# A change to a kernel

A Trainium2 kernel in raw Bass. Each change is traced through the code before it is run; then its result is given, and at the end why.

## The inputs

From the reference program:

~~~python
D_MODEL = 1024
BATCH = 1
SEQ = 512
DEPTH = 1
D_MIX = D_MODEL
D_MLSTM = D_MIX // 2
D_POOL = D_MIX - D_MLSTM
N_MLSTM_HEADS = 4
HEAD_DIM = D_MLSTM // N_MLSTM_HEADS
POOL_WINDOWS = (2, 4, 8, 16)
N_POOL_GROUPS = len(POOL_WINDOWS)
POOL_GROUP_DIM = D_POOL // N_POOL_GROUPS
N_DIRS = 2
N_GATE_COLS = N_DIRS * 2 * N_MLSTM_HEADS
D_IN_PROJ = 4 * D_MLSTM + N_GATE_COLS + D_POOL
D_FF = 4 * D_MODEL
CHUNK = 128
EPS = 1e-6
SSD_EXPAND = 2
D_INNER = SSD_EXPAND * D_MODEL
SSD_HEAD_DIM = 64
SSD_HEADS = D_INNER // SSD_HEAD_DIM
SSD_GROUPS = 4
SSD_HEADS_PER_GROUP = SSD_HEADS // SSD_GROUPS
SSD_STATE = 128
SSD_CONV = 4
SSD_CHUNK = 128
SSD_CONV_DIM = D_INNER + 2 * SSD_GROUPS * SSD_STATE
MLA_HEADS = 16
MLA_Q_LORA = 256
MLA_KV_LORA = 128
MLA_NOPE = 64
MLA_ROPE = 32
MLA_QK_DIM = MLA_NOPE + MLA_ROPE
MLA_V_DIM = 64
MLA_WIDTH = MLA_HEADS * MLA_V_DIM
ROPE_THETA = 10000.0
ATTN_Q_BLOCK = 128
D_FF_2 = 2816
FFN_CONV = 3
NORM_EPS = 1e-6
OFF_Z = D_INNER
def setup_inputs(seed=0):
    out = dict(first_inputs(seed))
    for name, value in second_inputs(seed + 1).items():
        if name != "x":
            out[name + "_2"] = value
    return out
def setup_inputs(seed=0):
    import zlib
    import numpy as np
    out = dict(_drawn_inputs(seed))
    spreads = {}
    factors = {'b_igate': 8.0,
     'g_head': 4.433,
     'norm_mix_g_2': 3.298,
     'conv_ssd_b_2': 4.123,
     'ssd_norm_g_2': 19.63,
     'q_a_norm_g_2': 8.0,
     'kv_a_norm_g_2': 8.0,
     'q_norm_g_2': 8.0,
     'k_norm_g_2': 8.0,
     'gate_b_2': 8.0,
     'norm_ffn_g_2': 11.54,
     'conv_ffn_b_2': 12.9,
     'd_skip_2': 42.096}
    for name, (base, spread) in spreads.items():
        noise = np.random.default_rng([zlib.crc32(name.encode()), seed]).standard_normal(out[name].shape)
        drawn = base * np.exp(spread * noise) if base else spread * noise
        out[name] = __import__('jax').numpy.asarray(drawn.astype(out[name].dtype))
    for name, factor in factors.items():
        out[name] = (out[name] * factor).astype(out[name].dtype)
    return out
~~~

## The kernel

This version passes the check below. Parts that the changes do not touch are left out, as marked.

~~~python
import numpy as np
import concourse.bass as bass
import concourse.mybir as mybir
P = 128
S = 512
D = 1024
KT = D // P
TOK = S // P
EPS = 1e-6
H1, DH = 4, 128
G1 = 36
WINDOWS = (2, 4, 8, 16)
SSD_H, SSD_P, SSD_G, XS_T, BC_T, TAPS = 32, 64, 4, 16, 8, 4
QH, QK, NOPE, ROPE, VD = 16, 96, 64, 32, 64
HU = 8
UP_T, TAPS_F = 22, 3
PAD = 8
SLAB = 16 * P
SLOTS = 3
# ... lines 20 to 37 left out
SLAB0, SLABS, FREED, PLACE, _freed, _freed_wide = {}, {}, {}, [], 0, 2
for _name, _whole, _first, _n in PLAN:
    SLAB0[_name], SLABS[_name] = len(PLACE), _n
    PLACE += range(STORED[_whole] + _first, STORED[_whole] + _first + _n)
    if _name in WIDE:
        FREED[_name], _freed_wide = _freed_wide, _freed_wide + _n
    elif _name not in OWN_BANKS:
        FREED[_name], _freed = _freed, _freed + 2 * _n
# ... lines 46 to 56 left out
def build(nc, x_d, slabs_d, ada_d, cols_d, gate_w_d, pool_w_d, consts_d, inv_d, rope_d, qkg_d, out_d):
# ... lines 58 to 60 left out
    K = 1024
    def at(name, shape, dt, offset):
        return nc.alloc_sbuf_tensor_at(name, [P] + shape, dt, offset=base + offset)
    x = at("x", [KT, S], f32, 0)
    raw = at("raw", [SLOTS, SLAB], f32, 16 * K)
    w_lo = at("w_lo", [SLOTS, SLAB], f32r, 16 * K)
    w_hi = at("w_hi", [SLOTS, SLAB], f32r, 40 * K)
    h = at("h", [2 * KT, S], f32r, 64 * K)
    h_hi, h_lo = h[:, 0:KT, :], h[:, KT:, :]
    A = 96 * K
# ... lines 71 to 95 left out
    ada_chunk = [at(f"ada_chunk_{n}", [2048], f32, place) for n, place in enumerate(ADA_AT)]
    ada_sum = [at(f"ada_sum_{n}", [2048], f32, place) for n, place in enumerate((SUM1, SUM2))]
# ... lines 98 to 129 left out
    h3_hi, h3_lo = h3[:, 0:KT, :], h3[:, KT:, :]
    u4 = at("u4", [2 * KT, S], f32r, A + 32 * K)
    u4_hi, u4_lo = u4[:, 0:KT, :], u4[:, KT:, :]
    xbc = at("xbc", [XS_T + BC_T, S], f32, A)
    qa = at("qa", [3, S], f32, A + 48 * K)
    mz = at("mz", [S], f32, A + 54 * K)
    xdt = at("xdt", [TOK, SSD_H * SSD_P], f32, 64 * K)
    cpad = at("cpad", [2, S + 4], f32, 0)
    cacc = at("cacc", [2, S], f32, 4 * K + 256)
    sm = at("sm", [1280], f32, A + 88 * K)
    p2 = [at(f"p2_{n}", [1280], f32, off) for n, off in enumerate((A + 93 * K, A + 98 * K, 0, 5 * K))]
    drow = at("drow", [4, S], f32, A + 88 * K)
# ... lines 142 to 153 stand in the diff
    ys_hi = at("ys_hi", [XS_T, S], f32r, 64 * K)
    ys_lo = at("ys_lo", [XS_T, S], f32r, A)
    mix = at("mix", [8, S], f32, A + 32 * K)
    gm = at("gm", [8, S], f32, A + 88 * K)
    q2 = at("q2", [QH, S], f32, A + 56 * K)
# ... lines 159 to 162 left out
    tt = [at(f"tt_{n}", [HU, QK], f32, place) for n, place in enumerate((A + 48 * K, A + 51 * K, 80 * K))]
    tsq = [at(f"tsq_{n}", [HU, QK], f32, place) for n, place in enumerate((12 * K, 83 * K))]
# ... lines 165 to 176 left out
    p3 = [at(f"p3_{n}", [1280], f32, place) for n, place in enumerate((80 * K, A + 48 * K))]
# ... lines 178 to 188 left out
    banks = [nc.alloc_psum_tensor(f"bank{n}", [P, S], f32) for n in range(8)]
    sems = {}
    def sem(name):
        if name not in sems:
            sems[name] = nc.alloc_semaphore(name)
        return sems[name]
    def col(name, n=0, first=0, rows=P):
        return cols[first:first + rows, bass.ds(COLS[name] + n, 1)]
# ... lines 197 to 203 left out
        def tell(self, ins, name, value):
            ins.then_inc(sem(name), 1)
            self.eng.wait_ge(sem(name), value)
# ... lines 207 to 238 left out
    sum_banks, z_banks = [banks[n] for n in (3, 4)], [banks[n] for n in (0, 5)]
# ... lines 240 to 242 left out
    def unit_product(eng, n):
        if n % 4 == 3 and n != 11:
            eng.wait_ge(sem("tile_done"), 2 * (UQ_AT + (UKV_AT,))[min(n // 4, 2)] + 2)
# ... lines 246 to 250 left out
    with block:
        @block.sync
        def _(sp):
# ... lines 254 to 258 left out
            for n in range(N_SLABS):
# ... lines 260 to 268 left out
                if n == SLAB0["xbc"] + 1:
                    sp.wait_ge(sem("bank_free_wide"), FREED["ff2b"] + KT)
                    sp.dma_start(spill_x, x[:]).then_inc(sem("x_spilled"), 16)
                if n >= SLOTS:
                    sp.wait_ge(sem("tile_done"), 2 * (n - SLOTS) + 2)
# ... lines 274 to 278 left out
                if n == UKV_AT:
                    sp.dma_start(raw[:, n % SLOTS, :].rearrange("p (c e) -> p c e", c=2),
                                 slabs_d[PLACE[n]:PLACE[n] + 2, :, 0:SLAB // 2].rearrange("c p e -> p c e"))\
                      .then_inc(sem(f"raw_in{n % SLOTS}"), 16)
                else:
                    sp.dma_start(raw[:, n % SLOTS, 0:width(n)], slabs_d[PLACE[n], :, 0:width(n)])\
                      .then_inc(sem(f"raw_in{n % SLOTS}"), 16)
# ... lines 286 to 290 left out
        def _(act):
            do = Steps(act, "act_step")
            n_sq, n_root = 0, 0
            def fn(out, in_, f, **kw):
                return act.activation(out, in_, f, **kw)
            def tile_ready(name, t):
                act.wait_ge(sem("tile_done"), 2 * SLAB0[name] + t + 1)
            def free(ins, name, t):
                do.tell(ins, "bank_free", FREED[name] + t + 1)
            def weight_head(n):
                act.wait_ge(sem(f"raw_in{n % SLOTS}"), 16 * (n // SLOTS) + 16)
                if n >= SLOTS:
                    act.wait_ge(sem("tile_done"), 2 * (n - SLOTS) + 2)
# ... lines 304 to 451 left out
            for half, name in enumerate(("ff1a", "ff1b")):
                for t in range(16):
# ... lines 454 to 456 left out
                    free(fn(relu[:, t % 2, :], banks[t % 2][:], ACT.Relu), name, t)
                    if t % 2:
                        weight_head(SLAB0[name] + t // 2 + 2)
                for n in range(8):
                    weight_head(SLAB0[name.replace("1", "2")] + n + 2)
                    if name == "ff1b":
                        unscaled_head(3, n, h_hi, gain[:, n:n + 1], ("bank_free_wide", FREED["ff2b"]))
# ... lines 464 to 466 left out
            weight_head(SLAB0["xbc"])
            heads(3, place=h3_hi)
            root_copy(2)
            act.wait_ge(sem("bank_free"), FREED["misc"] + 2)
            for t in (2, 3):
                tile_ready("misc", t)
                free(fn(qa[:, t, :] if t < 3 else mz[:], banks[t % 2][:], ACT.Copy), "misc", t)
            weight_head(SLAB0["xbc"] + 1)
# ... lines 475 to 477 left out
            def latent_roots():
                act.wait_ge(sem("latent_mean"), 2)
                for n, width in enumerate((2 * P, P)):
                    do.tell(fn(rs_l[:, n, :], latent_banks[n][:], ACT.Sqrt, scale=D / width, bias=eps), "latent_root", n + 1)
# ... lines 482 to 484 left out
            do(fn(small[0:32, 1:2], col("a_log", 0, 0, 32), ACT.Exp))
            do.tell(fn(drow[0:32, 3, :], drow[0:32, 2, :], ACT.Ln), "dt_ln", 1)
            act.wait_ge(sem("cpad_zeroed"), 1)
            def conv_in(n):
                tile_ready("xbc", n)
                if n >= 2:
                    act.wait_ge(sem("conv_done"), n - 1)
                do(fn(cpad[:, n % 2, TAPS - 1:TAPS - 1 + S], banks[n % 2][:], ACT.Copy))
                free(fn(cacc[:, n % 2, :], banks[n % 2][:], ACT.Identity, scale=col("conv_w", TAPS * n + TAPS - 1), bias=col("conv_b", n)),
                     "xbc", n)
                if n % 2:
                    weight_head(SLAB0["xbc"] + n // 2 + 2)
            def conv_out(n):
                act.wait_ge(sem("conv_done"), n + 1)
                do.tell(fn(xbc[:, n, :], cacc[:, n % 2, :], ACT.Silu), "xbc_ready", n + 1)
            conv_in(0)
            for n in range(XS_T + BC_T):
                if n + 1 < XS_T + BC_T:
                    conv_in(n + 1)
                conv_out(n)
                if n == 5:
                    latent_roots()
                if n == 3:
# ... lines 508 to 521 stand in the diff
                if hd >= 4:
                    act.wait_ge(sem("pv2_done"), TOK * (hd // 2 - 1))
                for j, lo, hi, used in paired(0):
                    if j < TOK - 1:
                        ins = fn(e2[:, used + P:used + hi - lo], sum_banks[hd % 2][:, lo + P:hi], ACT.Exp, bias=shift[:, j, :])
                        if j < TOK - 2:
# ... lines 528 to 530 left out
                for j, lo, hi, used in paired(0):
                    ins = fn(e2[:, used:used + P], clipped[:, hd % 2, lo:lo + P], ACT.Exp, bias=shift[:, j, :])
                    if j != TOK - 2:
                        do(ins)
                    else:
                        do.tell(ins, "e2_made", hd + 1)
# ... lines 537 to 552 stand in the diff
                free(fn(mix[:, t, :] if t < 8 else gm[:, t - 8, :], banks[t % 2][:], ACT.Sigmoid, bias=col("gate_b", t)),
                     "gates", t)
                if t % 2:
                    weight_head(SLAB0["gates"] + t // 2 + 2)
            act.dma_start(rope[:], rope_d).then_inc(sem("rope_in"), 16)
            act.dma_start(qk_g[:], qkg_d).then_inc(sem("rope_in"), 16)
            weight_head(SSD_AT[1] + 1)
            act.wait_ge(sem("gain_turned"), 1)
            do.tell(fn(nope_gain[0:NOPE, :], banks[5][0:NOPE, 0:1], ACT.Copy), "gain_ready", 1)
# ... lines 562 to 564 left out
            def query_in(n):
# ... lines 566 to 569 left out
                do.tell(fn(tt[n % 2][:, :, 0:NOPE], by_head(first, NOPE), ACT.Copy), "unit_taken", n + 1)
# ... lines 571 to 578 left out
            def value_in(n):
                c, tok = n // 4 - 2, n % 4
                do.tell(fn(v2[:, tok, S * c:S * c + S], unit_banks[n % 2][1][:], ACT.Copy), "unit_taken", n + 1)
            def unit_out(n):
                queries, c, tok = n < 8, n // 4 % 2, n % 4
                act.wait_ge(sem("heads_turned"), n + 1)
                for half in range(2):
                    h0 = 8 * c + 4 * half
                    ins = fn((q2 if queries else k2)[0:QK, h0:h0 + 4, P * tok:P * tok + P],
                             turned_banks(n)[half][0:QK, :].rearrange("p (h t) -> p h t", h=4), ACT.Copy,
                             scale=nope_gain if queries else 1.0)
# ... lines 590 to 593 left out
            def unit_root(n):
                act.wait_ge(sem("unit_summed"), n + 1)
                do.tell(fn(stat[:, n % 2, 1, :], stat[:, n % 2, 0, :], ACT.Sqrt, scale=1.0 / QK, bias=eps), "unit_root", n - 7)
            for first, slab in ((0, SSD_AT[3]), (4, SSD_AT[5])):
# ... lines 598 to 607 left out
                if first:
                    act.wait_ge(sem("unit_summed"), 8)
                    do.tell(fn(q_root[:], q_sum[:], ACT.Sqrt, scale=1.0 / QK, bias=eps), "q_root", 1)
# ... lines 611 to 615 left out
            act.wait_ge(sem("tile_done"), 2 * SSD_AT[7] + 2)
# ... lines 617 to 630 left out
            for step in range(QH + 1):
                if step < QH:
# ... lines 633 to 635 left out
                    for i, lo, hi, used in spans(1):
                        act.wait_ge(sem("max_made"), TOK * hd + i + 1)
                        do.tell(fn(p3[hd % 2][:, used:used + hi], banks[i][:, 0:hi], ACT.Exp,
                                   scale=q_scale[:, TOK * (hd // HU) + i, hd % HU:hd % HU + 1],
                                   bias=mx[:, hd % 2, 1, i:i + 1], accum_out=mx[:, hd % 2, 2, i:i + 1]),
                                "p3_made", TOK * hd + i + 1)
                if step:
                    hd = step - 1
                    place = pt[hd % 2]
# ... lines 645 to 661 left out
            act.wait_ge(sem("bank_free"), FREED["upa"] + 2)
# ... lines 663 to 678 left out
        def _(dve):
            do = Steps(dve, "dve_step")
            n_root = 0
            def free(ins, name, t, which="bank_free"):
                do.tell(ins, which, FREED[name] + t + 1)
            def weight_tail(n):
                dve.wait_ge(sem("w_head"), n + 1)
                part = slice(0, width(n))
                do.tell(dve.tensor_tensor(w_lo[:, n % SLOTS, part], raw[:, n % SLOTS, part], w_hi[:, n % SLOTS, part].bitcast(f32),
                                          ALU.subtract), "w_split", n + 1)
            def split(hi, lo, src):
                do(dve.tensor_copy(hi, src))
                return dve.tensor_tensor(lo, src, hi.bitcast(f32), ALU.subtract)
# ... lines 692 to 699 left out
            def add_to_x(name, gate=None, wide=False, total=0, between=None, weighted=None, unscaled=None):
                for m in range(KT):
# ... lines 702 to 704 left out
                    dve.wait_ge(sem("tile_done"), 2 * s + (2 if wide else m % 2 + 1))
                    bank = banks[(2 if wide else 0) + m % 2]
                    if gate is None:
                        ins = dve.tensor_tensor(x[:, m, :], bank[:], x[:, m, :], ALU.add)
                    else:
                        ins = dve.scalar_tensor_tensor(x[:, m, :], bank[:], mod[:, gate + m:gate + m + 1], x[:, m, :],
                                                       ALU.mult, ALU.add)
                    free(ins, name, m, "bank_free_wide" if wide else "bank_free")
                    if total:
# ... lines 714 to 718 left out
                        else:
                            do(dve.tensor_tensor(square, x[:, m, :], x[:, m, :], ALU.mult))
                            if weighted is not None:
                                ins = dve.scalar_tensor_tensor(t0[:], square, weighted[:, m:m + 1], t0[:], ALU.mult, ALU.add)
# ... lines 723 to 726 left out
                            ins = dve.tensor_tensor(acc, acc, square, ALU.add)
# ... lines 728 to 739 left out
            def add_chunk(n):
# ... lines 741 to 744 left out
                else:
                    ins = dve.scalar_tensor_tensor(acc, ada_chunk[n][:], c_act[:, n % KT:n % KT + 1], acc, ALU.mult, ALU.add)
# ... lines 747 to 757 left out
            def modulated(stage, scale, shift=None, place=(h_hi, h_lo), slab=None):
# ... lines 759 to 773 left out
                for k in range(KT):
# ... lines 775 to 778 left out
                    if shift is None:
                        ins = dve.tensor_tensor(place[1][:, k, :], src, head, ALU.subtract)
                    else:
                        ins = dve.scalar_tensor_tensor(place[1][:, k, :], src, mod[:, shift + k:shift + k + 1], head,
# ... lines 783 to 846 left out
            def weighted(n):
                head, back = n // 2, n % 2
                place = p1[:, back, :]
# ... lines 850 to 857 left out
            def normalised(n):
# ... lines 859 to 868 left out
                for t in range(TOK):
                    out, num, scale = hm[:, t, head, :], halves[t // 2][:, t % 2, 0:DH], den_col[:, back, t:t + 1]
                    if back:
                        ins = dve.scalar_tensor_tensor(out, num, scale, out, ALU.mult, ALU.add)
# ... lines 873 to 904 left out
            for head in range(H1):
                scale = head_scale[:, TOK * head:TOK * head + TOK].unsqueeze(2).to_broadcast([P, TOK, DH])
# ... lines 907 to 941 left out
            do(dve.tensor_scalar(square_gain, square_gain, EPS, None, ALU.add))
            for half, (up, down) in enumerate((("ff1a", "ff2a"), ("ff1b", "ff2b"))):
                for t in range(16):
                    dve.wait_ge(sem("bank_free"), FREED[up] + t + 1)
                    do.tell(dve.tensor_tensor(asq[:], relu[:, t % 2, :], relu[:, t % 2, :], ALU.mult), "relu_used",
                            16 * half + t + 1)
                    do.tell(split(a_hi[:, t, :], a_lo[:, t, :], asq[:]), "a_ready", 16 * half + t + 1)
                    if t % 2:
                        weight_tail(SLAB0[up] + t // 2 + 2)
                add_to_x(down, GT2, wide=True, total=2 * half, weighted=square_gain if half else None,
                         unscaled=(3, h_hi, h_lo, lambda m: twice[:, m:m + 1]) if half else None)
            modulated(3, lambda k: twice[:, k:k + 1], place=(h3_hi, h3_lo), slab=SLAB0["misc"])
            def first_tiles(name, places):
                dve.wait_ge(sem("tile_done"), 2 * SLAB0[name] + 2)
                dve.wait_ge(sem("root_copied"), n_root - 2)
                for t in range(2):
                    free(dve.tensor_tensor(places[t], first_banks[t][:], rs[:], ALU.mult), name, t)
            first_tiles("misc", [qa[:, t, :] for t in range(2)])
            weight_tail(SLAB0["xbc"] + 1)
            dve.wait_ge(sem("bank_free"), FREED["misc"] + 4)
            d0, d1, d2, d3 = (drow[0:32, n, :] for n in range(4))
            do(dve.tensor_scalar(d0, mz[0:32, :], col("dt_bias", 0, 0, 32), None, ALU.add))
            do.tell(dve.scalar_tensor_tensor(d1, d0, -1.0, d0, ALU.mult, ALU.min), "dt_negabs", 1)
            dve.wait_ge(sem("dt_exp"), 1)
            do.tell(dve.tensor_scalar(d2, d1, 1.0, None, ALU.add), "dt_onep", 1)
            do(dve.scalar_tensor_tensor(d1, d2, -1.0, d1, ALU.add, ALU.subtract))
# ... lines 968 to 970 left out
            do(dve.tensor_tensor(d3, d3, d1, ALU.subtract))
            do(dve.scalar_tensor_tensor(d0, d0, 0.0, d3, ALU.max, ALU.add))
            do(dve.tensor_scalar(d1, d0, small[0:32, 1:2], -1.0, ALU.mult, ALU.mult))
            do(dve.memset(d2, 1.0))
            do(dve.tensor_tensor_scan(acum[0:32, :], d2, d1, 0.0, ALU.mult, ALU.add))
            dve.wait_ge(sem("acum_zeroed"), 1)
            do(dve.tensor_copy(acum_parts[0:32, :], acum[0:32, :]))
            do(dve.tensor_tensor(acum_parts[32:64, :], acum[0:32, :], acum_parts[0:32, :].bitcast(f32), ALU.subtract))
            do.tell(dve.tensor_scalar(d3, acum[0:32, :], -1.0, None, ALU.mult), "dt_rows", 1)
            def latent(n, first, last):
                dve.wait_ge(sem("latent_root"), n + 1)
                do(dve.reciprocal(rs_l[:, n, :], rs_l[:, n, :]))
                for k in range(first, last):
                    do(dve.scalar_tensor_tensor(qa[:, k, :], qa[:, k, :], col("qa_g", k), rs_l[:, n, :], ALU.mult, ALU.mult))
            def dt_weighted(n):
                quad, tok = n // 4, n % 4
                dve.wait_ge(sem("xs_turned"), n + 1)
                scale = dt_col[:, tok, 8 * quad:8 * quad + 8].unsqueeze(2).to_broadcast([P, 8, SSD_P])
                do.tell(dve.tensor_tensor(xdt[:, tok, S * quad:S * quad + S].rearrange("p (h e) -> p h e", h=8),
                                          banks[2 + n % 2][:].rearrange("p (h e) -> p h e", h=8), scale, ALU.mult),
                        "xdt_made", n + 1)
            for n in range(XS_T + BC_T):
                dve.wait_ge(sem("bank_free"), FREED["xbc"] + n + 1)
                acc, pad = cacc[:, n % 2, :], cpad[:, n % 2, :]
                for tap in range(TAPS - 1):
                    ins = dve.scalar_tensor_tensor(acc, pad[:, tap:tap + S], col("conv_w", TAPS * n + tap), acc,
                                                   ALU.mult, ALU.add)
                    if tap < TAPS - 2:
# ... lines 999 to 1005 stand in the diff
                if n == 13:
                    latent(1, 2, 3)
                if n == 5:
                    dve.wait_ge(sem("dt_col_ready"), 1)
                if n % 2 and 5 <= n < 21:
                    for unit in (n - 5, n - 4):
# ... lines 1012 to 1030 stand in the diff
                    bank, first = score_place(j)
                    dve.wait_ge(sem("s2_done"), 2 * g + (1 if j == 2 else 2))
                    ins = dve.tensor_copy(sm[:, used:used + hi - lo], banks[bank][:, first:first + hi - lo])
                    if j >= 2:
                        do.tell(ins, "s2_taken", 2 * g + j - 1)
                    else:
                        do(ins)
                two, two_more = diagonals(sm, 0)
                keep = keep_up.unsqueeze(1).to_broadcast([P, 2, P])
                do(dve.tensor_tensor(two, two, keep, ALU.mult))
                do(dve.tensor_tensor(two_more, two_more, keep, ALU.mult))
            def weighted_scores(hd):
                dve.wait_ge(sem("e2_made"), hd + 1)
# ... lines 1044 to 1074 stand in the diff
                do.tell(split(qn_hi[:, k, :], qn_lo[:, k, :], qa[:, k, :]), "qn_made", 1 + (k + 1) % 3)
            dve.wait_ge(sem("rope_in"), 32)
            half = ROPE // 2
            cos, sin = rope[:, 0, :, :], rope[:, 1, :, :]
            def gains(keys):
                return (qk_g[:, keys, first:first + half].unsqueeze(1).to_broadcast([P, TOK, half]) for first in (NOPE, NOPE + half))
# ... lines 1081 to 1083 left out
            for keys, table in ((1, k_rope), (0, q_rope)):
# ... lines 1085 to 1089 left out
                if keys:
# ... lines 1091 to 1093 left out
                    do(dve.tensor_reduce(k_sum, squared, AX.X, ALU.add))
# ... lines 1095 to 1097 left out
                    do(dve.tensor_tensor(kr_col[:], table[:, 0, :, :], table[:, 1, :, :], ALU.add))
            def mixed_ssd(m):
                dve.wait_ge(sem("tile_done"), 2 * SSD_AT[m] + 2)
                do.tell(dve.tensor_tensor(mix[:, m, :], mix[:, m, :], banks[2 + m % 2][:], ALU.mult), "bank_free_wide",
                        FREED["ssd_a"] + m + 1)
            def unit_sums(n):
                tok = n % 4
                dve.wait_ge(sem("unit_squared"), n + 1)
                if n < 8:
                    do.tell(dve.tensor_reduce(q_sum[:, n, :], tsq[0][:], AX.X, ALU.add), "unit_summed", n + 1)
                else:
                    do(dve.tensor_reduce(stat[:, n % 2, 0, :], tsq[n % 2][:, :, 0:NOPE], AX.X, ALU.add))
                    do.tell(dve.tensor_scalar(stat[:, n % 2, 0, :], stat[:, n % 2, 0, :], k_sum[:, tok:tok + 1], None, ALU.add),
                            "unit_summed", n + 1)
            def keys_scaled(n):
                tok, scale, place = n % 4, stat[:, n % 2, 2, :], tt[(n - 8) % 3]
                dve.wait_ge(sem("unit_root"), n - 7)
                do(dve.reciprocal(scale, stat[:, n % 2, 1, :]))
                dve.wait_ge(sem("heads_turned"), 8 if n < 11 else n - 2)
                do(dve.tensor_tensor(place[:, :, 0:NOPE], unit_banks[n % 2][0][:].rearrange("p (h e) -> p h e", h=HU),
                                     scale.unsqueeze(2).to_broadcast([P, HU, NOPE]), ALU.mult))
                do.tell(dve.tensor_tensor(place[:, :, NOPE:QK], kr_col[:, tok, :].unsqueeze(1).to_broadcast([P, HU, ROPE]),
                                          scale.unsqueeze(2).to_broadcast([P, HU, ROPE]), ALU.mult), "heads_scaled", n + 1)
            def queries_roped(n):
# ... lines 1122 to 1126 left out
                place = tt[n % 2][:, :, NOPE:QK]
                along, across = (q_rope[:, s, tok, :].unsqueeze(1).to_broadcast([P, HU, ROPE]) for s in range(2))
                do(dve.tensor_tensor(place, raw_rope, along, ALU.mult))
                do(dve.tensor_tensor(turned[:, :, 0:half], raw_rope[:, :, half:], across[:, :, 0:half], ALU.mult))
                do(dve.tensor_tensor(turned[:, :, half:], raw_rope[:, :, 0:half], across[:, :, half:], ALU.mult))
                do.tell(dve.tensor_tensor(place, place, turned[:], ALU.add), "heads_scaled", n + 1)
# ... lines 1133 to 1183 left out
            for m in range(8):
                dve.wait_ge(sem("tile_done"), 2 * SLAB0["mla"] + m + 1)
# ... lines 1186 to 1193 left out
                if m in (4, 5, 6, 7):
                    for k in range(2 * m - 8, 2 * m - 6):
                        do(dve.scalar_tensor_tensor(x[:, k, :], x[:, k, :], col("g_final", k), root_bank[:], ALU.mult, ALU.mult))
            do.tell(dve.memset(mean[:], 1.0 / D), "mean_set", 2)
            do(dve.memset(fpad[:], 0.0))
            add_to_x("wo", total=3, unscaled=(4, u4_hi, u4_lo, lambda m: col("g_ffn2", m)))
            modulated(4, lambda k: col("g_ffn2", k), slab=SLAB0["upa"])
            first_tiles("upa", [fpad[:, m, TAPS_F - 1:TAPS_F - 1 + S] for m in range(2)])
            for up, pairs in (("upa", range(16)), ("upb", range(16, UP_T))):
                for pair in pairs:
                    place = pair - pairs[0]
                    if pair:
                        weight_tail(SLAB0[up] + place + 2)
                    for m in range(2):
                        dve.wait_ge(sem("bank_free"), FREED[up] + 2 * place + m + 1)
                        tile = 2 * pair + m
                        acc, pad = facc[:, m, :], fpad[:, m, :]
                        if pair == 0:
                            do(dve.tensor_scalar(acc, pad[:, TAPS_F - 1:TAPS_F - 1 + S], col("convf_w", TAPS_F * tile + TAPS_F - 1),
                                                 col("convf_b", tile), ALU.mult, ALU.add))
                        for tap in range(TAPS_F - 1):
                            ins = dve.scalar_tensor_tensor(acc, pad[:, tap:tap + S], col("convf_w", TAPS_F * tile + tap),
                                                           acc, ALU.mult, ALU.add)
# ... lines 1217 to 1222 left out
                    do.tell(split(a_hi[:, place, :], a_lo[:, place, :], fa[:]), "fa_made", pair + 1)
                if up == "upa":
                    add_to_x("downa", wide=True)
            for m in range(KT):
                dve.wait_ge(sem("tile_done"), 2 * SLAB0["downb"] + m + 1)
                free(dve.tensor_tensor(x[:, m, :], banks[m % 2][:], x[:, m, :], ALU.add), "downb", m)
                do.tell(dve.tensor_copy(small[:, 2:3], small[:, 0:1]), "x_final", m + 1)
                if m in (1, 3):
                    weight_tail(SLAB0["downb"] + m // 2 + 2)
        @block.gpsimd
        def _(pool):
# ... lines 1234 to 1239 left out
            for g, size in enumerate(WINDOWS):
                pool.wait_ge(sem("bank_free"), FREED["u"] + g + 1)
                do(pool.tensor_tensor(win[:, 0, 1:UW], u[:, g, 0:UW - 1], u[:, g, 1:UW], ALU.add))
                w, reach, margin = 0, 1, 1
                while 2 * reach < size:
                    a0, a1 = margin + reach, UW - margin - reach
                    do(pool.tensor_tensor(win[:, 1 - w, a0:a1], win[:, w, a0 - reach:a1 - reach],
                                          win[:, w, a0 + reach:a1 + reach], ALU.add))
                    margin, w, reach = margin + reach, 1 - w, 2 * reach
                do(pool.tensor_tensor(mixed1[:, g, :], win[:, w, PAD:PAD + S], inv[:, g, :], ALU.mult))
                do.tell(pool.tensor_tensor(mixed1[:, g, :], mixed1[:, g, :], u[:, g, PAD:PAD + S], ALU.subtract), "pooled", g + 1)
            pool.wait_ge(sem("total_ready"), 1)
            do.tell(pool.memset(acum_parts[:].bitcast(f32), 0.0), "acum_zeroed", 1)
            pool.wait_ge(sem("x_spilled"), 16)
# ... lines 1254 to 1265 stand in the diff
                    total = group_total(pair // 4)
                    do.tell(pool.tensor_tensor(total, total, group_square(pair), ALU.add), "square_added", pair - pair // 4)
            for hd in range(QH):
                for i, lo, hi, used in spans(1):
                    if i % 2 == 0:
# ... lines 1271 to 1274 left out
        def _(pe):
            n_sq = 0
            def three(out, w, a, start, stop):
                pe.matmul(out, w[0], a[0], start=start, stop=False)
                pe.matmul(out, w[0], a[1], start=False, stop=False)
                return pe.matmul(out, w[1], a[0], start=False, stop=stop)
            def weights(slab, tile, n=1):
                part = slice(P * tile, P * (tile + n))
                return w_hi[:, slab % SLOTS, part], w_lo[:, slab % SLOTS, part]
            def product(name, hi, lo, kt=KT, slabs=None, stage=None, between=None, made=None):
                wide = name in WIDE
                bank0, which = (2, "bank_free_wide") if wide else (0, "bank_free")
                for n in range(SLABS[name]) if slabs is None else slabs:
                    slab = SLAB0[name] + n
                    if n == 1 and between is not None:
                        between()
                    pe.wait_ge(sem("w_split"), slab + 1)
                    if n == 0 and stage is not None:
                        if FREED[name]:
                            pe.wait_ge(sem("bank_free"), FREED[name])
                        for k in range(KT):
                            pe.wait_ge(sem("h_ready"), KT * (stage - 1) + k + 1)
                            for m in range(2):
                                last = three(banks[m][:], weights(slab, KT * m + k), (hi[:, k, :], lo[:, k, :]), k == 0,
                                             k == KT - 1)
                                if k == KT - 1:
                                    last.then_inc(sem("tile_done"), 1)
                        continue
                    for m in range(1 if wide else 2):
                        t = n if wide else 2 * n + m
                        if FREED[name] + t > 1:
                            pe.wait_ge(sem(which), FREED[name] + t - 1)
                        for k in range(kt):
                            if t == 0 and made is not None:
                                pe.wait_ge(sem(made[0]), made[1] + k + 1)
                            last = three(banks[bank0 + t % 2][:], weights(slab, (16 if wide else KT) * m + k),
                                         (hi[:, k, :], lo[:, k, :]), k == 0, k == kt - 1)
                        last.then_inc(sem("tile_done"), 2 if wide else 1)
# ... lines 1313 to 1330 left out
            def product_from_unscaled(name, u, h, stage, totals):
                slab = SLAB0[name]
                pe.wait_ge(sem("w_split"), slab + 1)
# ... lines 1334 to 1341 left out
                last.then_inc(sem("tile_done"), 2)
                pe.wait_ge(sem("w_split"), slab + 2)
                pe.wait_ge(sem("bank_free"), FREED[name])
                for k in range(KT):
                    pe.wait_ge(sem("h_ready"), KT * (stage - 1) + k + 1)
                    for m in range(2):
                        last = three(banks[m][:], weights(slab + 1, KT * m + k), (h[0][:, k, :], h[1][:, k, :]), k == 0, k == KT - 1)
                        if k == KT - 1:
                            last.then_inc(sem("tile_done"), 1)
# ... lines 1351 to 1370 left out
            def tile(name, t):
                slab, m = SLAB0[name] + t // 2, t % 2
                pe.wait_ge(sem("w_split"), slab + 1)
                pe.wait_ge(sem("bank_free"), FREED[name] + t - 1)
                for k in range(KT):
                    last = three(banks[m][:], weights(slab, KT * m + k), (h_hi[:, k, :], h_lo[:, k, :]), k == 0, k == KT - 1)
                last.then_inc(sem("tile_done"), 1)
            def value_tile(name, m):
                slab = SLAB0[name]
                pe.wait_ge(sem("w_split"), slab + 1)
                pe.wait_ge(sem("bank_free"), FREED[name] + m - 1)
# ... lines 1382 to 1386 left out
                last.then_inc(sem("tile_done"), 1)
# ... lines 1388 to 1397 left out
            pe.wait_ge(sem("w_split"), 1)
            for k in range(KT):
                pe.wait_ge(sem("h_ready"), k + 1)
                gates = three(banks[5][:], (gw_hi[:, k, :], gw_lo[:, k, :]), (h_hi[:, k, :], h_lo[:, k, :]), k == 0, k == KT - 1)
                if k == KT - 1:
                    gates.then_inc(sem("gates_done"), 1)
                for m in range(2):
                    last = three(banks[m][:], weights(0, KT * m + k), (h_hi[:, k, :], h_lo[:, k, :]), k == 0, k == KT - 1)
                    if k == KT - 1:
                        last.then_inc(sem("tile_done"), 1)
# ... lines 1408 to 1448 left out
            pe.wait_ge(sem("bank_free"), FREED["v_0"] + 2)
            broadcast(0)
            pass_scores(0)
            for n in range(2 * H1):
# ... lines 1453 to 1460 left out
                if n + 1 < 2 * H1:
                    if n + 1 == 4:
                        pe.wait_ge(sem("bank_free"), FREED["k_1"] + 2)
# ... lines 1464 to 1482 left out
            for n in range(4):
                slab = SLAB0["out"] + n
                pe.wait_ge(sem("w_split"), slab + 1)
# ... lines 1486 to 1489 left out
                if n == 0:
                    pe.wait_ge(sem("bank_free"), FREED["out"])
                    for k in (4, 5, 6, 7, 0, 1, 2, 3):
                        (hi, lo), at_k = mixed(k)
                        pe.wait_ge(sem("pool_split" if k >= 4 else "y_split"), at_k + 1)
                        for m in range(2):
                            last = three(banks[m][:], weights(slab, KT * m + k), (hi[:, at_k, :], lo[:, at_k, :]), k == 4, k == 3)
                            if k == 3:
                                last.then_inc(sem("tile_done"), 1)
# ... lines 1499 to 1503 left out
                for m in range(2):
                    pe.wait_ge(sem("bank_free"), FREED["out"] + 2 * n + m - 1)
# ... lines 1506 to 1508 left out
                    last.then_inc(sem("tile_done"), 1)
            total_square(1)
            spread_root(1)
            for half in "ab":
                product("ff1" + half, h_hi, h_lo, stage=2 if half == "a" else None)
                product("ff2" + half, a_hi, a_lo, 16, made=("a_ready", 0 if half == "a" else 16))
# ... lines 1515 to 1519 left out
            product_from_unscaled("misc", (h_hi, h_lo), (h3_hi, h3_lo), 3, two_totals)
            def latent_means():
                pe.wait_ge(sem("latent_squares"), 3)
                for n, tiles in enumerate(((0, 1), (2,))):
# ... lines 1524 to 1526 left out
            def turn_inputs(n):
# ... lines 1528 to 1531 left out
                for m in range(4):
                    last = pe.transpose(banks[2 + n % 2][:, P * m:P * m + P], xbc[:, 4 * quad + m, P * tok:P * tok + P], ident)
                last.then_inc(sem("xs_turned"), 1)
            for slab in range(SLABS["xbc"]):
                product("xbc", h3_hi, h3_lo, slabs=(slab,), between=latent_means)
# ... lines 1537 to 1548 left out
            def running_sums(hd):
                if hd >= 2:
                    pe.wait_ge(sem("row_used"), hd - 1)
                pe.matmul(sum_banks[hd % 2][:], pick[:, hd:hd + 1].to_broadcast([P, P]), acum_parts[:], start=True, stop=True)\
                  .then_inc(sem("bc2_done"), 1)
            def group_scores(g):
                pe.wait_ge(sem("xbc_ready"), XS_T + SSD_G + g + 1)
                for j, lo, hi, used in sorted(spans(0), key=lambda block_row: block_row[0] != 2):
                    if g == 0 and j == 0:
                        pe.wait_ge(sem("bank_free"), FREED["xbc"] + XS_T + BC_T)
# ... lines 1559 to 1561 left out
                    last = pe.matmul(banks[bank][:, first:first + hi - lo], xbc[:, XS_T + g, P * j:P * j + P],
                                     xbc[:, XS_T + SSD_G + g, lo:hi], start=True, stop=True)
                    if j >= 2:
                        last.then_inc(sem("s2_done"), 1)
            def z_tile(pair):
                slab, m = SLAB0["z"] + pair // 2, pair % 2
                pe.wait_ge(sem("w_split"), slab + 1)
                if pair != 1:
                    pe.wait_ge(sem("bank_free"), FREED["z"] + pair - 1)
# ... lines 1571 to 1576 stand in the diff
                    pe.wait_ge(sem("ys_made"), pair)
                for nth, (j, lo, hi, used) in enumerate(paired(0)):
                    for half in range(2):
                        hd = 2 * pair + half
                        last = pe.matmul(banks[6][64 * half:64 * half + 64, lo:hi],
                                         xdt[:, j, SSD_P * hd:SSD_P * hd + SSD_P], p2[hd % 4][:, used:used + hi - lo],
                                         start=nth == 0, stop=nth == TOK - 1)
                    last.then_inc(sem("pv2_done"), 1)
            for hd in range(2):
# ... lines 1586 to 1600 stand in the diff
            def group_means(groups):
# ... lines 1602 to 1612 stand in the diff
                  .then_inc(sem("gain_turned"), 1)
            def unit(n):
                queries, tok, c = n < 8, slice(P * (n % 4), P * (n % 4) + P), n // 4 % 2
                slab = UQ_AT[c] if queries else UKV_AT
                slot = slab % SLOTS
                pe.wait_ge(sem("w_split"), slab + 1)
                pe.wait_ge(sem("qn_made"), 3 if queries else 1)
                if n == 0:
                    pe.wait_ge(sem("bank_free"), FREED["gates"] + 16)
# ... lines 1622 to 1631 left out
                for half, (lo, hi) in enumerate(((0, NOPE), (NOPE, wide))):
                    for k in range(kt):
                        kk = k if queries else 2
                        last = three(unit_banks[n % 2][half][:, 0:HU * (hi - lo)], (qn_hi[:, kk, tok], qn_lo[:, kk, tok]),
                                     (columns(w_hi, k, lo, hi), columns(w_lo, k, lo, hi)), k == 0, k == kt - 1)
                if n % 4 == 3 and n != 11:
                    last.then_inc(sem("tile_done"), 2)
                else:
                    last.then_inc(sem("unit_done"), 1)
            def turn_heads(n):
# ... lines 1642 to 1644 left out
                if n == 9:
                    pe.wait_ge(sem("bank_free_wide"), FREED["ssd_a"] + 8)
# ... lines 1647 to 1652 left out
            for t in range(8):
                pe.wait_ge(sem("w_split"), SSD_AT[t] + 1)
                pe.wait_ge(sem("bank_free_wide"), FREED["ssd_a"] + t - 1)
                if t == 1:
                    gain_turn()
                for k in range(16):
                    if t == 0:
                        pe.wait_ge(sem("ys_split"), k + 1)
                    last = three(banks[2 + t % 2][:], weights(SSD_AT[t], k), (ys_hi[:, k, :], ys_lo[:, k, :]), k == 0, k == 15)
                    if k == 15:
                        last.then_inc(sem("tile_done"), 2)
# ... lines 1664 to 1720 left out
            for t in range(4, 2 * SLABS["upa"]):
                slab, m = SLAB0["upa"] + t // 2, t % 2
                pe.wait_ge(sem("w_split"), slab + 1)
                if t >= 6:
                    pe.wait_ge(sem("bank_free"), FREED["upa"] + t - 5)
                for k in range(KT):
                    last = three(up_banks[t // 2][m][:], weights(slab, KT * m + k), (h_hi[:, k, :], h_lo[:, k, :]), k == 0, k == KT - 1)
                last.then_inc(sem("tile_done"), 1)
# ... lines 1729 to 1795 left out
    at = np.arange(P)
# ... lines 1797 to 1815 left out
~~~

## The check

Each version is built for the chip and then run in the instruction-level simulator with its race detector on. The run must end, and the outputs must be finite and agree with the reference within bounds. A version can fail by a data race, a semaphore race, a deadlock, NaN or inf, wrong values, a read of memory that it has not written, or a refusal by the build. The simulator fills memory that was never written with NaN and refuses most reads of bytes that still belong to an earlier tile.

## Change 1, to the kernel above

~~~diff
--- before.py
+++ after.py
@@ -142,12 +142,11 @@
     acum = at("acum", [S], f32, A + 97 * K)
     acum_parts = at("acum_parts", [S], f32r, A + 103 * K)
     nac_col = at("nac_col", [TOK, SSD_H], f32, A + 105 * K)
-    acum_col = at("acum_col", [TOK, SSD_H], f32, 15 * K)
     clipped = at("clipped", [2, S], f32, 10 * K)
     dt_col = at("dt_col", [TOK, SSD_H], f32, A + 105 * K + 512)
     rope = at("rope", [2, TOK, ROPE // 2], f32, A + 105 * K)
     qk_g = at("qk_g", [2, QK], f32, A + 104 * K)
-    zt = at("zt", [S], f32, A + 54 * K)
+    zt = [at(f"zt_{n}", [S], f32, place) for n, place in enumerate((A + 54 * K, 14 * K))]
     rs_g = at("rs_g", [SSD_G, S], f32, A + 97 * K)
     sq_l = at("sq_l", [3, S], f32, 8 * K + 256)
     rs_l = at("rs_l", [2, S], f32, A + 99 * K)
@@ -508,14 +507,13 @@
                     act.wait_ge(sem("dt_turned"), 1)
                     for first, place in ((0, nac_col), (P, dt_col)):
                         do(fn(place[:], banks[4][:, first:first + P].rearrange("p (t g) -> p t g", t=TOK), ACT.Copy))
-                    do(fn(acum_col[:], banks[4][:, 0:P].rearrange("p (t g) -> p t g", t=TOK), ACT.Copy, scale=-1.0))
                     do.tell(fn(kr_col[:], banks[7][:].rearrange("p (t g) -> p t g", t=TOK)[:, :, 64:64 + ROPE], ACT.Copy),
                             "dt_col_ready", 1)
             def half_tanh(pair):
                 act.wait_ge(sem("tile_done"), 2 * SLAB0["z"] + pair + 1)
-                if pair:
-                    act.wait_ge(sem("z_used"), pair)
-                do.tell(fn(zt[:], z_banks[pair % 2][:], ACT.Tanh, scale=0.5), "z_tanh", pair + 1)
+                if pair >= 2:
+                    act.wait_ge(sem("z_used"), pair - 1)
+                do.tell(fn(zt[pair % 2][:], z_banks[pair % 2][:], ACT.Tanh, scale=0.5), "z_tanh", pair + 1)
             def exponentials(hd):
                 act.wait_ge(sem("diag_clipped"), hd + 1)
                 e2, shift = p2[hd % 4], nac_col[:, :, hd:hd + 1]
@@ -537,16 +535,20 @@
             for hd in range(2):
                 exponentials(hd)
             for pair in range(XS_T):
+                half_tanh(pair)
                 if pair + 1 < XS_T:
                     for hd in (2 * pair + 2, 2 * pair + 3):
                         exponentials(hd)
-                half_tanh(pair)
                 if pair % 2:
                     weight_head(SLAB0["z"] + pair // 2 + 2)
-            for g in range(SSD_G):
+            def group_root(g):
                 act.wait_ge(sem("group_mean"), g + 1)
                 do.tell(fn(rs_g[:, g, :], group_banks[g][:], ACT.Sqrt, bias=eps), "group_root", g + 1)
+            for g in range(SSD_G - 1):
+                group_root(g)
             for t in range(16):
+                if t == 2:
+                    group_root(SSD_G - 1)
                 tile_ready("gates", t)
                 if t >= 12:
                     act.wait_ge(sem("ys_split"), 4 * (t - 11))
@@ -999,7 +1001,7 @@
                         do(ins)
                     else:
                         do.tell(ins, "conv_done", n + 1)
-                if n % 2:
+                if n % 2 and n < XS_T + BC_T - 1:
                     weight_tail(SLAB0["xbc"] + n // 2 + 2)
                 if n == 9:
                     latent(0, 0, 2)
@@ -1012,19 +1014,20 @@
                         dt_weighted(unit)
             def gate(pair):
                 dve.wait_ge(sem("z_tanh"), pair + 1)
-                free(dve.scalar_tensor_tensor(zt[:], zt[:], 1.0, z_banks[pair % 2][:], ALU.add, ALU.mult), "z", pair)
+                free(dve.scalar_tensor_tensor(zt[pair % 2][:], zt[pair % 2][:], 1.0, z_banks[pair % 2][:], ALU.add, ALU.mult), "z", pair)
             def gated_pair(pair):
                 y = xbc[:, pair, :]
                 dve.wait_ge(sem("pv2_done"), TOK * (pair + 1))
                 do.tell(dve.scalar_tensor_tensor(y, y, col("d_skip", pair), banks[6][:], ALU.mult, ALU.add), "ys_made", pair + 1)
-                do.tell(dve.scalar_tensor_tensor(y, zt[:], 0.5, y, ALU.mult, ALU.mult), "z_used", pair + 1)
+                do.tell(dve.scalar_tensor_tensor(y, zt[pair % 2][:], 0.5, y, ALU.mult, ALU.mult), "z_used", pair + 1)
             def diag_clipped(hd):
                 dve.wait_ge(sem("bc2_done"), hd + 1)
                 if hd >= 2:
                     dve.wait_ge(sem("e2_made"), hd - 1)
-                do.tell(dve.tensor_tensor(clipped[:, hd % 2, :].rearrange("p (j t) -> p j t", j=TOK),
-                                          sum_banks[hd % 2][:].rearrange("p (j t) -> p j t", j=TOK),
-                                          acum_col[:, :, hd:hd + 1].to_broadcast([P, TOK, P]), ALU.min), "diag_clipped", hd + 1)
+                do.tell(dve.scalar_tensor_tensor(clipped[:, hd % 2, :].rearrange("p (j t) -> p j t", j=TOK),
+                                                 nac_col[:, :, hd:hd + 1].to_broadcast([P, TOK, P]), -1.0,
+                                                 sum_banks[hd % 2][:].rearrange("p (j t) -> p j t", j=TOK),
+                                                 ALU.mult, ALU.min), "diag_clipped", hd + 1)
             do.tell(dve.memset(mean[:], 1.0 / (4 * P)), "mean_set", 1)
             def masked_scores(g):
                 for j, lo, hi, used in sorted(paired(0), key=lambda block_row: block_row[0] != 2):
@@ -1044,31 +1047,36 @@
                 do.tell(dve.tensor_tensor(p2[hd % 4][:], p2[hd % 4][:], sm[:], ALU.mult), "p2_made", hd + 1)
             for hd in range(2):
                 diag_clipped(hd)
+            weight_tail(SLAB0["z"] + 1)
             masked_scores(0)
             for hd in range(2):
                 weighted_scores(hd)
+            diag_clipped(2)
             for pair in range(XS_T):
                 if pair + 1 < XS_T:
-                    for hd in (2 * pair + 2, 2 * pair + 3):
-                        diag_clipped(hd)
+                    diag_clipped(2 * pair + 3)
                 if pair:
                     gated_pair(pair - 1)
+                gate(pair)
+                if pair % 2 == 0 and pair:
+                    weight_tail(SLAB0["z"] + pair // 2 + 1)
                 if pair % 4 == 3 and pair + 1 < XS_T:
                     masked_scores(pair // 4 + 1)
                 if pair + 1 < XS_T:
-                    for hd in (2 * pair + 2, 2 * pair + 3):
-                        weighted_scores(hd)
-                gate(pair)
+                    weighted_scores(2 * pair + 2)
+                    if pair + 2 < XS_T:
+                        diag_clipped(2 * pair + 4)
+                    weighted_scores(2 * pair + 3)
             gated_pair(XS_T - 1)
+            weight_tail(SLAB0["gates"] + 1)
             for g in range(SSD_G):
                 dve.wait_ge(sem("group_root"), g + 1)
                 do(dve.reciprocal(rs_g[:, g, :], rs_g[:, g, :]))
                 for k in range(4 * g, 4 * g + 4):
-                    do(dve.scalar_tensor_tensor(zt[:], xbc[:, k, :], col("ssd_g", k), rs_g[:, g, :], ALU.mult, ALU.mult))
-                    do.tell(split(ys_hi[:, k, :], ys_lo[:, k, :], zt[:]), "ys_split", k + 1)
-                if g == 0:
-                    dve.wait_ge(sem("w_split"), SLAB0["gates"] + 2)
-                weight_tail(SLAB0["gates"] + g + 2)
+                    do(dve.scalar_tensor_tensor(zt[0][:], xbc[:, k, :], col("ssd_g", k), rs_g[:, g, :], ALU.mult, ALU.mult))
+                    do.tell(split(ys_hi[:, k, :], ys_lo[:, k, :], zt[0][:]), "ys_split", k + 1)
+                    if k % 4 == 1:
+                        weight_tail(SLAB0["gates"] + g + 2)
             for n in range(SSD_G, 8):
                 weight_tail(SLAB0["gates"] + n + 2)
             for k in (2, 0, 1):
@@ -1254,12 +1262,6 @@
             pool.wait_ge(sem("h_scaled"), 3 * KT)
             do.tell(pool.memset(cpad[:], 0.0), "cpad_zeroed", 1)
             for pair in range(XS_T):
-                if pair % 2:
-                    n = SLAB0["z"] + pair // 2 + 2
-                    pool.wait_ge(sem("w_split"), n)
-                    pool.wait_ge(sem("w_head"), n + 1)
-                    do.tell(pool.tensor_tensor(w_lo[:, n % SLOTS, :], raw[:, n % SLOTS, :], w_hi[:, n % SLOTS, :].bitcast(f32),
-                                               ALU.subtract), "w_split", n + 1)
                 pool.wait_ge(sem("z_used"), pair + 1)
                 do(pool.tensor_tensor(group_square(pair), xbc[:, pair, :], xbc[:, pair, :], ALU.mult))
                 if pair % 4:
@@ -1571,6 +1573,13 @@
                 for k in range(KT):
                     last = three(z_banks[pair % 2][:], weights(slab, KT * m + k), (h3_hi[:, k, :], h3_lo[:, k, :]), k == 0, k == KT - 1)
                 last.then_inc(sem("tile_done"), 1)
+            def gates_tile(t):
+                slab, m = SLAB0["gates"] + t // 2, t % 2
+                pe.wait_ge(sem("w_split"), slab + 1)
+                pe.wait_ge(sem("bank_free"), FREED["gates"] + t - 1)
+                for k in range(KT):
+                    last = three(banks[m][:], weights(slab, KT * m + k), (h3_hi[:, k, :], h3_lo[:, k, :]), k == 0, k == KT - 1)
+                last.then_inc(sem("tile_done"), 1)
             def pair_values(pair):
                 pe.wait_ge(sem("p2_made"), 2 * pair + 2)
                 if pair:
@@ -1586,15 +1595,22 @@
                 running_sums(hd)
             z_tile(0)
             group_scores(0)
+            z_tile(1)
             for hd in (2, 3):
                 running_sums(hd)
             for pair in range(XS_T):
-                if pair + 1 < XS_T:
-                    z_tile(pair + 1)
+                if pair:
+                    if pair + 1 < XS_T:
+                        z_tile(pair + 1)
+                    else:
+                        gates_tile(0)
+                    if pair + 2 < XS_T:
+                        running_sums(2 * pair + 4)
                 pair_values(pair)
                 if pair + 2 < XS_T:
-                    for hd in (2 * pair + 4, 2 * pair + 5):
-                        running_sums(hd)
+                    if pair == 0:
+                        running_sums(4)
+                    running_sums(2 * pair + 5)
                 if pair % 4 == 2 and pair + 2 < XS_T:
                     group_scores(pair // 4 + 1)
             pe.wait_ge(sem("mean_set"), 1)
@@ -1602,11 +1618,11 @@
                 for g in groups:
                     pe.wait_ge(sem("square_added"), 3 * (g + 1))
                     pe.matmul(group_banks[g][:], mean[:], group_total(g), start=True, stop=True).then_inc(sem("group_mean"), 1)
-            def last_means():
-                group_means([SSD_G - 1])
             group_means(range(SSD_G - 1))
-            pe.wait_ge(sem("bank_free"), FREED["gates"])
-            product("gates", h3_hi, h3_lo, between=last_means)
+            gates_tile(1)
+            group_means([SSD_G - 1])
+            for t in range(2, 2 * SLABS["gates"]):
+                gates_tile(t)
             def gain_turn():
                 pe.wait_ge(sem("gain_made"), 1)
                 pe.transpose(banks[5][0:QK, 0:P], q_rope[:, 0, 0:QK // ROPE, :].rearrange("p a e -> p (a e)"), ident)\
~~~

### Trace

1. The hunks, in order.
 - Allocation: `acum_col` (15K, 512 B) goes; `zt` becomes two 2 KiB tiles at A+54K and 14K..16K.
 - ACT: the `acum_col` copy goes. `half_tanh` uses `zt[pair % 2]` and waits `z_used` one pair later. It moves ahead of the exponentials. `group_root(3)` moves to `t == 2` of the gates loop.
 - DVE conv loop: the last `weight_tail` (z+1) leaves.
 - DVE `gate`, `gated_pair`, `diag_clipped`: new operands.
 - DVE main loop: reordered, and it now holds the z tails. The group loop's tails move to `k % 4 == 1`.
 - Pool: its weight tails go.
 - PE: new `gates_tile`; `z_tile(1)` comes earlier; `gates_tile(0)` runs in trip 15; the running sums are interleaved; group means come around `gates_tile(1)`.

2. `zt[1]`, bytes 14K..16K. Does a live tile sit there? `clipped` ends at 14K, `p2[3]` at 10K, and `raw` starts at 16K. `sq_l` spans 8K+256..14K+256, so it overlaps by 256 B. Its mean matmuls raise `latent_mean`, which ACT waits for in `latent_roots` before any `half_tanh`. The old `x` there is spilled before Pool raises `cpad_zeroed`, which ACT also waits for. `tsq[0]` (12K..15K) belongs to the units, after all gates. The place of `kr_col` is left out. On the printed lines this closes.

3. Reuse of `zt`. `half_tanh(2)` waits `z_used` >= 1, so `gated_pair(0)` has read `zt[0]`. `half_tanh(15)` waits 14, which is `gated_pair(13)` on `zt[1]`. The split loop writes `zt[0]` on DVE after `gated_pair(14)`, whose `do.tell` was waited for. Closed.

4. `diag_clipped`: is the new instruction equal and legal? It computes min(nac_col * -1, sum). The removed copy was bank 4 with scale -1, and `nac_col` is that bank unscaled, so the values match. There is one SBUF tensor input and one PSUM tensor input; the Trainium skill's PSUM page allows a VectorE instruction one PSUM tensor. `nac_col` is written before `dt_col_ready`, which DVE waits for at n == 5. `rope` overwrites that place only after the gates. Closed.

5. Weight tails. The conv loop ends at n=21 with xbc+12 = z. Then comes z+1 explicitly, pairs 2,4..14 give z+2..z+8 (z+8 = gates), and gates+1 follows `gated_pair(15)`. The group loop gives gates+2..+5, then +6..+9. None is missing or doubled. Heads: ACT pair 1 makes z+2, and DVE pair 2 takes it. Pair 13 makes z+8, taken at pair 14. Pair 15 makes gates+1.

6. Is there a cycle?
 - Trip 0: PE issues sums 0,1, `z_tile(0)`, scores 0, `z_tile(1)`, sums 2,3, then `pair_values(0)` on `p2_made` 2. DVE reaches 2 after e2 0,1. Sum 4 needs row 2's use; `diag_clipped(2)` is already issued before the DVE loop. Sum 5 needs head 3, whose clip needs only `bc2_done` 4.
 - Trip 1: `z_tile(2)` needs `w_split` z+2 (tail z+1, done) and gate(0). Sum 6 needs exp(4), which needs clip 4 (DVE trip 0) and `pv2_done` 4. `pair_values(1)` needs `ys_made` 1, and DVE trip 1 gives it after clip 5. Clip 6 needs `bc2_done` 7, issued before `pair_values(1)`.
 - Trip 13: sums 30,31 and clips 29,30. Trip 14: clip 31, and tail z+8 comes before weighted 30.
 - Trip 15: `gates_tile(0)` needs `w_split` gates+1 and gate(14), both from DVE trip 14.
 - `row_used` lines are left out, but the head order is kept. No cycle is found.

7. Gates phase for liveness. ACT handles t=0,1, makes head gates+2, and then waits `group_mean` 4, which PE gives after `gates_tile(1)`. Tail gates+2 at k=1 meets that head. Tail gates+5 at k=13 needs ACT t=7, whose tile uses slab gates+3, tailed at k=5. ACT t=12 waits `ys_split` 4. No cycle.

8. Mix writes. `mix[0]`, `mix[1]` (A+32K..A+36K) now precede `group_mean` 4. They cover xbc tiles 16 and 17. `group_scores(3)` was issued in PE trip 10, before `gates_tile(0)`, and matmuls complete in order. Where `group_total` lies is left out.

9. Bank handover at the z/gates border. `FREED["gates"]` is `FREED["z"]` + 16 (z and gates slabs are contiguous in the tails); call it F. DVE raises `bank_free` to F in gate(15). ACT raises it next by `free(..., "gates", 0)`, to F+1. Is ACT's increment ordered behind DVE's? Formerly PE ran `pe.wait_ge(sem("bank_free"), FREED["gates"])` before any gates tile, so ACT's `tile_ready("gates", 0)` implied gate(15).

10. In the changed code `gates_tile(0)` waits only `FREED["gates"] + t - 1` = F-1, which is gate(14). ACT then passes these waits before its increment:
 - `half_tanh(15)`: tile z15 and `z_used` 14.
 - `weight_head(gates+1)`: `raw_in` and `tile_done` of z+6.
 - `group_root(0..2)`: `group_mean` 1..3. Those matmuls follow `pair_values(15)`, which needs `p2_made` 32 and `ys_made` 15. They also need `square_added` 9, which covers pairs up to 11.
 - `tile_ready("gates", 0)`: `gates_tile(0)`, after gate(14).

11. Does any of these imply gate(15)? In DVE trip 15 the order is `gated_pair(14)`, which raises `ys_made` to 15 and then `z_used`, then gate(15). `ys_made` 15 comes before gate(15), and `p2_made` 32 is from trip 14. Nothing in the list follows gate(15). So with the count at F-1, both gate(15) on DVE and the first gates sigmoid on ACT can deliver the next increment.

12. Who waits on that value? `gates_tile(1)` waits `bank_free` >= F, meant as gate(15). ACT's increment can meet it while DVE still reads bank 5. DVE's own `do.tell` wait at F can be met the same way, so it no longer proves gate(15) complete. ACT's own wait F+1 needs both, but it comes after its increment.

13. The earlier border, xbc to z, shows the contrast: gate(0) waits `z_tanh` 1 from ACT after all its xbc frees, so those increments are ordered. The later border has lost its order.

14. Weighing. Arithmetic, slots, tail coverage and liveness close. The fault is the shared counter `bank_free` at value F, with unordered increments from DVE gate(15) and ACT gates tile 0. The missing order exists on every schedule, though DVE will probably be first in time. Data faults in bank 5 or `zt[1]` are not shown. The forecast is a semaphore race reported at this border.

Verdict before the run: it fails with a semaphore race (chance of passing: 14 in 100).

### Result

The version failed with a semaphore race.

~~~text
SemaphoreRace: Activation (I-2093) increments semaphore 140:bank_free from 104 to 105 and is not ordered after DVE (I-5210)'s wait for it >= 104, which can be met by DVE (I-5208) (incremented it to 104) and also by this update: on hardware the wait may pass after either.
~~~

## Trying a fix

Steps 9 to 12 found this fault: F is 104, the wait at I-5210 follows the increment of `gate(15)`, and I-2093 is ACT's first gates `free`. ACT can wait for 104 itself; that keeps `gates_tile(0)` early, which a wait in `gates_tile(0)` on PE would not.

~~~diff
--- before.py
+++ after.py
@@ -547,4 +547,5 @@
             for g in range(SSD_G - 1):
                 group_root(g)
+            act.wait_ge(sem("bank_free"), FREED["gates"])
             for t in range(16):
                 if t == 2:
~~~

ACT's increment to 105 now follows the increment to 104 that the waits on DVE and PE count, so neither can be met early. No cycle arises: `gate(15)` needs `z_tanh` 16, which ACT issues earlier, and PE work already queued. No count or byte changes. The remaining risk is a hidden second fault in left-out places, such as `group_total` under `mix` or a group bank under `gates_tile(0)`. Passing is likely. Chance of passing: 82 in 100.

The patched version passed the check.

The run confirms the cure, in the simulator and not on a chip: ACT now waits for gate(15)'s increment before its own, and no second fault showed. The patch adds the missing order and keeps `gates_tile(0)` early. It gives up only the chance that ACT's first gates sigmoid overlaps `gate(15)`. ACT is not the only place for the wait: waiting for `FREED["gates"]` in `gates_tile(0)` would also restore the order. The tile would still come before `pair_values(15)` on PE, but both would be held until `gate(15)`. The forecast's risks concerned left-out lines and did not show.

## Why change 1 failed

The deciding rule is that an increment which a `>=` wait did not count, but which can also meet it, must be ordered after that wait, or after the increments that the wait counted; the message states the first half. Before the change, `pe.wait_ge(sem("bank_free"), FREED["gates"])` stood before any gates tile and gave ACT that order through `tile_ready("gates", 0)`.

Chip harm is unclear. `gates_tile(1)` could pass its wait early but writes `banks[1]`, while `gate(15)` reads bank 5. A DVE instruction stands between `gate(15)` and the read of `zt[1]`, and the Trainium skill's VectorE page reports that one intervening op removed the stale read.

The trace in hindsight. The forecast was right, and steps 9 to 12 decided it. One clause of step 6 is too narrow: `diag_clipped(3)` waits for `e2_made` 2 as well as `bc2_done` 4, but DVE has already met that count in `weighted_scores(1)`, so no cycle follows. Step 14's "Data faults in bank 5 or `zt[1]`" stays unshown, because the message reports only the order of the increments. Steps 2, 6 and 8 rested partly on left-out lines (`kr_col`, `row_used`, `group_total`); the patched version, which keeps these changes, raised no fault there in the simulator.

To carry over. When a wait on a shared counter is removed or lowered, check whether the engine that next increments that counter is still ordered behind the previous engine's last increment.
